# A change to a kernel

A Trainium2 kernel in raw Bass. Each change is traced through the code before it is run; then its result is given, and at the end why.

## The inputs

From the reference program:

~~~python
D_MODEL = 1024
BATCH = 1
SEQ = 512
DEPTH = 1
D_MIX = D_MODEL
DN_WIDTH = D_MIX // 2
DN_HEAD_K = 128
DN_HEAD_V = 128
DN_HEADS = DN_WIDTH // DN_HEAD_V
CONV_WIDTH = 4
CHUNK = 64
DF_WIDTH = D_MIX - DN_WIDTH
DF_HEAD_QK = 64
DF_HEAD_V = 2 * DF_HEAD_QK
DF_HEADS = DF_WIDTH // DF_HEAD_V
Q_BLOCK = 128
EPS = 1e-6
DN_QK = DN_HEADS * DN_HEAD_K
DN_V = DN_HEADS * DN_HEAD_V
DF_QK = DF_HEADS * 2 * DF_HEAD_QK
DF_V = DF_HEADS * DF_HEAD_V
COL_SIZES = (DN_QK, DN_QK, DN_V, DN_V, DN_HEADS, DN_HEADS, DF_QK, DF_QK, DF_V, DF_V)
IN_COLS = sum(COL_SIZES)
COL_OFFSETS = tuple(int(o) for o in np.cumsum(COL_SIZES)[:-1])
N_META = 16
D_FF = 2816
RET_HEADS = 4
RET_DK = 256
RET_DV = 512
RET_CHUNK = 128
ATT_HEADS = 8
ATT_DH = 128
IDX_HEADS = 8
IDX_DH = 64
TOPK_MAX = 256
DSA_QBLOCK = 32
ROPE_THETA = 10000.0
RET_QK = RET_HEADS * RET_DK
RET_V = RET_HEADS * RET_DV
ATT_W = ATT_HEADS * ATT_DH
IDX_Q = IDX_HEADS * IDX_DH
D_IN = sum(IN_SPLITS)
_drawn_inputs = setup_inputs
def setup_inputs(seed=0):
    out = dict(first_inputs(seed))
    for name, value in second_inputs(seed + 1).items():
        if name != "x":
            out[name + "_2"] = value
    return out
def setup_inputs(seed=0):
    import zlib
    import numpy as np
    out = dict(_drawn_inputs(seed))
    spreads = {}
    factors = {'q_gain': 2.765,
     'k_gain': 3.041,
     'lambda_q1': 8.0,
     'lambda_k1': 8.0,
     'lambda_k2': 21.64,
     'df_out_gain': 2.93,
     'ffn1_norm_2': 5.893,
     'mix_norm_2': 4.23,
     'ffn2_norm_2': 7.811,
     'final_norm_2': 8.269,
     'lambda_q2': 3.98}
    for name, (base, spread) in spreads.items():
        noise = np.random.default_rng([zlib.crc32(name.encode()), seed]).standard_normal(out[name].shape)
        drawn = base * np.exp(spread * noise) if base else spread * noise
        out[name] = __import__('jax').numpy.asarray(drawn.astype(out[name].dtype))
    for name, factor in factors.items():
        out[name] = (out[name] * factor).astype(out[name].dtype)
    return out
~~~

## The kernel

This version passes the check below. Parts that the changes do not touch are left out, as marked.

~~~python
from contextlib import ExitStack
import numpy as np
import concourse.bass as bass
from concourse import mybir
F32 = mybir.dt.float32
F32R = mybir.dt.float32r
ALU = mybir.AluOpType
ACT = mybir.ActivationFunctionType
AX = mybir.AxisListType
P = 128
D = 1024
KD = D // P
T = 512
M = 16
TT = M + T
HALF = TT // 2
TQ = slice(M, TT)
NQ = T // P
# ... lines 19 to 36 left out
ATT_H = 8
K_TOP = 128
SLOTS = 4
RING = 4
LO_PIECES = 4
SQUARES_BEFORE_LAST = 1 + KD + 2 * 2 * KD + RET_H * 8
LAST_COLS = [(0, 256), (256, T)]
# ... lines 44 to 46 left out
def results():
    r = []
    add = lambda key, blocks=0: r.append((key, blocks))
# ... lines 50 to 63 left out
        for key in aside_results(point):
# ... lines 65 to 114 left out
        for key, blocks in done_beside(s):
            add(key, blocks)
    for key, blocks in done_beside(IX_STEPS):
        add(key, blocks)
# ... lines 119 to 130 stand in the diff
        add(("ao", j), 1)
    for hd in range(RET_H):
        if hd:
# ... lines 134 to 184 left out
    for count, first, last in STRETCHES:
# ... lines 186 to 203 left out
HO_POINT = {**{n: POINTS * (n + 1) + 2 for n in range(NQ - 1)}, **{4 + j: DF_START + 8 * j + 15 for j in range(3)}}
# ... lines 205 to 210 left out
def norm_at(p, stage):
    return [i for i in range(8) if norm_point(i) + stage == p]
# ... lines 213 to 228 left out
ATT_STEPS = ATT_H * NQ
PAIR_STEPS = 2 * NQ
# ... lines 231 to 240 left out
HEADS_EARLY = ATT_H - 2
def att_step(s):
    pair, r = divmod(s, PAIR_STEPS)
    return pair, r % 2, r // 2
def att_head(s):
    pair, j, _ = att_step(s)
# ... lines 247 to 253 left out
    for key, _ in projection_keys(g):
# ... lines 255 to 272 left out
        cost, places, before = sum(u[3] for u in todo), PAIR_STEPS, 0
# ... lines 274 to 284 left out
ROTATED = [k for k, _ in RESULTS if k[0] in ("ik", "iq", "aq", "ak")]
TURNED = {k: i + 1 for i, k in enumerate(ROTATED)}
PLACE = {}
# ... lines 288 to 335 left out
BLOCK = {}
# ... lines 337 to 339 left out
    BLOCK[_key] = _b
# ... lines 341 to 351 left out
BLOCKS = _b
BLOCKS_PADDED = -(-BLOCKS // RING) * RING
# ... lines 354 to 379 left out
N_KEPT = CONST["causal"][1]
# ... lines 381 to 406 left out
class Own:
    def __init__(self, engine, sem):
        self.engine, self.sem, self.count, self.last = engine, sem, 0, None
    def own(self, ins):
        self.count += 1
        ins.then_inc(self.sem, 1)
        self.last = (self.sem, self.count)
    def sig(self, ins, sem, value):
        ins.then_inc(sem, 1)
        self.last = (sem, value)
    def sync(self):
        self.engine.wait_ge(*self.last)
def build(nc, w_dram, x_dram, meta_dram, const_dram, small_dram, rot_dram, dec_dram, out_dram):
    with ExitStack() as ctx:
        def sb(name, shape, dt=F32, scope=ctx):
            return scope.enter_context(nc.sbuf_tensor(name, shape, dt))
        def sem(name):
            return ctx.enter_context(nc.semaphore(name))
        w_raw = [sb(f"w_raw{i}", [P, 1024]) for i in range(RING)]
        w_hi = [sb(f"w_hi{i}", [P, 1024], F32R) for i in range(RING)]
        w_lo = [sb(f"w_lo{i}", [P, 1024], F32R) for i in range(RING)]
        h = sb("h", [P, KD, TT])
        const = sb("const", [P, N_KEPT])
# ... lines 430 to 433 left out
        xt = [sb(f"xt{i}", [P, TT]) for i in range(2)]
# ... lines 435 to 448 left out
        with ExitStack() as scope:
            fb = lambda name, shape, dt=F32, scope=scope: sb(name, shape, dt, scope)
            qkv = fb("qkv", [P, 12, T])
            dsz = fb("dsz", [P, 4, T])
            dqk = fb("dqk", [P, 8, T])
            dv = fb("dv", [P, NQ, T])
            with ExitStack() as after:
                mixed_hi = fb("mixed_hi", [P, KD, T], F32R, after)
                mixed_lo = fb("mixed_lo", [P, KD, T], F32R, after)
            state0 = fb("state", [P, 4, P])
            work = [fb(f"dn_{name}", [P, 4, P]) for name in DN_WORK[:-2]]
            work += [x[:, 0:T].rearrange("p (h c) -> p h c", h=4) for x in xt]
            Sx = [[fb(f"score{i}{c}", [P, T]) for c in range(2)] for i in range(2)]
            Pm = [Sx[i][0] for i in range(2)]
            PTs = fb("prob_t", [P, T])
            sz = qkv[:, 4:12, 0:2 * P].rearrange("p (a j) t -> p a j t", a=2)
            mx = [fb(f"mx{i}", [P, 2]) for i in range(2)]
            sums_ = [fb(f"sum{i}", [P, 2]) for i in range(2)]
            ab = fb("ab", [P, NQ, 8])
            tA = fb("tA", [P, NQ, 4])
            tB = fb("tB", [P, NQ, 4])
            beta = fb("beta", [P, NQ, 4])
            g = fb("g", [P, NQ, 4])
            g_chunk = fb("g_chunk", [P, 2, NQ, 4])
            nea = fb("nea", [P, 4])
            sm = fb("sm", [P, 4, NQ, 4])
# ... lines 475 to 480 stand in the diff
            f_lo = sb("f_lo", [P, KF, TT], F32R, scope)
        with ExitStack() as mix:
            mb = lambda name, shape, dt=F32, scope=mix: sb(name, shape, dt, scope)
            x2_hi = mb("x2_hi", [P, KD, TT], F32R)
            x2_lo = mb("x2_lo", [P, KD, TT], F32R)
            with ExitStack() as scope:
                aq = [mb("aq0", [P, 2, T], F32, scope)]
# ... lines 488 to 491 left out
            ga = ya[:GATES_KEPT] + [buffer[:, 0:T] for buffer in (*xt, rs[GATE_RS])]
            xm = mb("few_tokens", [P, KD, 48], F32R)
            with ExitStack() as att:
                with ExitStack() as scope:
                    iq = mb("iq", [P, 4, T], F32, scope)
                aq += [mb("aq1", [P, 2, T], F32, att)]
                av += [mb("av1", [P, NQ, 2 * P], F32, att)]
                ak = [mb(f"ak{i}", [P, 2, TT], F32, att) for i in range(2)]
# ... lines 500 to 502 left out
                with ExitStack() as scope:
                    ix_rot = mb("ix_rot", [P, 2, TT], F32, scope)
                    ik = mb("ik", [P, T], F32, scope)
                    iw = mb("iw", [P, NQ, 8], F32, scope)
# ... lines 507 to 540 left out
        s_lo = sem("w_lo_made")
        s_used = sem("w_block_used")
        s_res = sem("result_ready")
# ... lines 544 to 562 left out
        s_da = sem("delta_scalar")
        s_df = sem("diff_vector")
        s_dfp = sem("diff_prob")
        s_dfa = sem("diff_scalar")
        s_rot = sem("rotated_copy")
# ... lines 568 to 573 stand in the diff
        s_afp = sem("att_prob")
        s_afa = sem("att_scalar")
        s_athi = sem("att_hi_made")
        s_avm = sem("meta_values_low")
# ... lines 578 to 596 left out
        rv_lo, rvm = y_lo, const[:, CAUSAL:N_KEPT]
# ... lines 598 to 602 left out
        rs0, squares0 = dsz[:, 0, :], [dqk[:, k, :] for k in range(KD)]
# ... lines 604 to 618 left out
        def wait_result(eng, key):
            kind, value = READY[key]
            eng.wait_ge({"used": s_used, "summed": s_sqd, "result": s_res}[kind], value)
        def evac_at(key):
            bank, n, count = PLACE[key]
            return s_evac[bank, n], count
        def wait_evac(eng, key):
            eng.wait_ge(*evac_at(key))
        def slot(key):
            bank, n, _ = PLACE[key]
            return psum[bank // 2][:, bank % 2 * 512:(bank % 2 + n) * 512]
        DT, qg, AT, N, U, Tm, Ns_a, Ns_b, Z, kdec, kbg, u = work
# ... lines 631 to 638 left out
        def _(sp):
# ... lines 640 to 646 left out
            sp.dma_start(const[:, CAUSAL:N_KEPT], const_dram[:, CAUSAL:N_KEPT]).then_inc(s_small, 16)
            sp.dma_start(const1[:], const_dram[:, N_KEPT:N_CONST]).then_inc(s_small, 16)
            sp.dma_start(h[:, :, 0:M], meta_dram).then_inc(s_small, 16)
            with sp.Fori(1, BLOCKS_PADDED // RING) as i:
                for j in range(RING):
                    sp.wait_ge(s_lo, i * (RING * LO_PIECES) + LO_PIECES * (j + 1 - RING))
                    sp.dma_start(w_raw[j][:], w_dram[i, j]).then_inc(s_raw[j], 16)
            for a, (c0, c1) in enumerate(LAST_COLS):
                for k0, k1 in STORES[a][:1] if a == len(LAST_COLS) - 1 else STORES[a]:
                    sp.wait_ge(s_y, out_made(a, k1))
                    sp.dma_start(out_dram[:, k0:k1, c0:c1], h[:, k0:k1, M + c0:M + c1]).then_inc(s_out, 16)
        @block.scalar
        def _(act):
            A = Own(act, s_a)
            made = {"w": 0, "sq": 0, "rs": 0, "x": 0, "table": None}
            def w_split(upto):
                while made["w"] < min(upto + 1, BLOCKS_PADDED):
                    b = made["w"]
                    act.wait_ge(s_raw[b % RING], 16 * (b // RING + 1))
                    if b >= RING:
                        act.wait_ge(s_used, b - RING + 1)
                    nc.scalar.activation(w_hi[b % RING][:], w_raw[b % RING][:], ACT.Copy).then_inc(s_hi, 1)
                    made["w"] += 1
            def ahead(key, blocks=1):
                w_split(BLOCK[key] + blocks - 1 + RING - 1)
            def squares(srcs):
                for src in srcs:
# ... lines 674 to 677 left out
                    nc.scalar.activation(square[q % 2][:, 0:w], src, ACT.Square).then_inc(s_sq, 1)
# ... lines 679 to 684 left out
            def rsqrt(key, scale, w):
# ... lines 686 to 692 left out
                if w == T:
                    src, dst = slot(key)[:, 0:T], rs0 if key == ("norm", 0) else rs[r % 2][:, 0:T]
                else:
                    src = slot(key)[:].rearrange("p (a c) -> p a c", a=2)[:, :, 0:HALF]
                    dst = rs[r % 2][:].rearrange("p (a c) -> p a c", a=2)
# ... lines 698 to 708 left out
            def copy_out(key, dst, func=ACT.Copy, w=T):
                wait_result(act, key)
                src = slot(key)[:, 0:w] if w != TT else ps_all(key)
                A.sig(nc.scalar.activation(halves(dst) if w == TT else dst, src, func), *evac_at(key))
            def ffn(i, c0):
# ... lines 714 to 718 left out
                def w_next(b, g, per):
                    b += RING - 1
                    act.wait_ge(s_raw[b % RING], g * (16 * per // RING) + 16 * (b // RING + 1))
                    act.wait_ge(s_used, g * per + (b - RING + 1))
                    nc.scalar.activation(w_hi[b % RING][:], w_raw[b % RING][:], ACT.Copy).then_inc(s_hi, 1)
                made["table"] = None
                def pair(g, first):
                    for j in range(2):
                        gk = ("gate", i, first + j)
                        w_next(b0 + 2 * (first + j), g, 4)
# ... lines 729 to 731 left out
                        w_next(b0 + 2 * (first + j) + 1, g, 4)
                        act.wait_ge(s_xt, g * 2 + (m0 + first + j + 1))
                        nc.scalar.activation(f_hi[:, g * 2 + (first + j), c0:TT], xt[j][:, c0:TT], ACT.Copy).then_inc(s_xhi, 1)
                pair(0, 0)
                with act.Fori(0, KF // 2 - 1) as g:
                    pair(g, 2)
                made["x"] += KF
                made["w"] += 2 * KF
                b1 = BLOCK[("down", i, 0)]
                assert made["w"] == b1 + RING - 1
                if i == 1:
                    for j in range(KD + 1):
                        if j < KD:
                            w_split(b1 + 3 * j + RING - 1)
                        if j:
                            wait_evac(act, ("down", i, j - 1))
                            nc.scalar.activation(x_hi[:, j - 1, :], h[:, j - 1, :], ACT.Copy, scale=sml("mix_gain", j - 1)).then_inc(s_uhi, 1)
                        if j < KD:
                            w_split(b1 + 3 * j + 2 + RING - 1)
                else:
                    nc.scalar.preload_act_table_set(LN_EXP)
                    for j in range(KD - 1):
# ... lines 754 to 759 stand in the diff
                    wait_evac(act, ("down", i, 6))
            for i in range(4):
                act.dma_start(h[:, 2 * i:2 * i + 2, TQ], x_dram[:, 2 * i:2 * i + 2]).then_inc(s_x[i], 16)
                if i == 0:
                    act.dma_start(small[:], small_dram).then_inc(s_gain, 16)
            act.dma_start(const[:, 0:CAUSAL], const_dram[:, 0:CAUSAL]).then_inc(s_const, 16)
# ... lines 766 to 768 left out
            for k in range(KD):
                if k % 2 == 0:
                    act.wait_ge(s_x[k // 2], 16)
                nc.scalar.activation(mixed_hi[:, k, :], h[:, k, TQ], ACT.Copy, scale=sml("norm_gain", k)).then_inc(s_uhi, 1)
                if k == 0:
                    act.wait_ge(s_half, 16)
                    nc.scalar.activation(w_hi[0][:, 0:512], w_raw[0][:, 0:512], ACT.Copy).then_inc(s_halfhi, 1)
                elif k == 1:
                    act.wait_ge(s_raw[0], 16)
                    nc.scalar.activation(w_hi[0][:, 512:1024], w_raw[0][:, 512:1024], ACT.Copy).then_inc(s_hi, 1)
                    made["w"] = 1
            for k in range(KD):
                if k in (0, 2):
                    w_split(1 + k // 2)
                nc.scalar.activation(squares0[k], h[:, k, TQ], ACT.Square).then_inc(s_sq, 1)
            made["sq"] = KD
            w_split(RING - 1)
# ... lines 786 to 789 left out
            for j in range(8):
                key = ("qkv", j)
                w_split(BLOCK[key] + RING)
# ... lines 793 to 810 left out
            A.own(nc.scalar.activation(beta[:], ab[:, :, 0:4], ACT.Exp, scale=-1.0))
            A.sync()
            A.own(nc.scalar.activation(tA[:], tA[:], ACT.Ln, bias=1.0))
            A.sig(nc.scalar.activation(nea[:], sml("a_log", 0, 4), ACT.Exp), s_da, 1)
# ... lines 815 to 817 left out
            w_split(BLOCK[ASIDE_DENSE[0]] + RING - 1)
# ... lines 819 to 822 left out
            def dsig(ins):
                da[0] += 1
                A.sig(ins, s_da, da[0])
            point = [FIRST_POINT]
            def aside():
# ... lines 828 to 831 left out
                for key in ASIDE_DENSE:
                    if dense_done(key) == p:
# ... lines 834 to 841 left out
                        src, dst = slot(key)[:, 0:T], (dsz if name == "dz" else dqk)[:, j % 8, :]
                        if name == "z":
                            src, dst = src.rearrange("p (a t) -> p a t", a=2), sz[:, :, j, :]
# ... lines 845 to 856 stand in the diff
                    A.sync()
                    squares([dqk[:, i, :]])
                for i, first in HO_POINT.items():
                    if p == first - 1 and i < 4:
                        A.sync()
                        squares_chunk(i)
                    elif p == first - 1:
# ... lines 864 to 957 left out
            def rotate(key, half, w, heads=None):
                i = rot[0]
                wait_result(act, key)
                if i >= 2:
                    act.wait_ge(s_turned, i - 1)
# ... lines 963 to 975 left out
            for j in range(4):
# ... lines 977 to 979 left out
                if j == 0:
                    act.wait_ge(s_turned, TURNED[("ik",)])
# ... lines 982 to 985 left out
            def projected(key):
# ... lines 987 to 995 left out
                else:
                    act.wait_ge(s_turned, len(ROTATED))
# ... lines 998 to 1047 left out
            act.wait_ge(s_used, BLOCK[("av", ATT_H // 2 - 1, 1)] + 2)
# ... lines 1049 to 1058 left out
            for hd in range(RET_H):
# ... lines 1060 to 1062 left out
                for j in range(1 if hd else 2, 4):
# ... lines 1064 to 1067 left out
                    dst = square[j % 2][:, 0:T] if j < 2 else square[j % 2][:]
# ... lines 1069 to 1102 left out
                w_split(BLOCK[("rg", hd, 3)] + 1 + 3)
# ... lines 1104 to 1122 left out
            for a, (c0, c1) in enumerate(LAST_COLS):
                key = ("norm", 4 + a)
                wait_result(act, key)
                part = rs[0][:, c0:c1]
# ... lines 1127 to 1133 stand in the diff
                act.dma_start(out_dram[:, k0:k1, c0:c1], h[:, k0:k1, M + c0:M + c1]).then_inc(s_out, 16)
            act.wait_ge(s_out, 16 * sum(len(stores) for stores in STORES))
        @block.vector
        def _(dve):
            V = Own(dve, s_v)
            made = {"rs": 0, "x": 0, "acc": 0}
            def split(makers, c0=0, k0=0, hi=x_hi, lo=x_lo, ks=None):
                d0 = c0 if hi is x_hi else 0
                ks = ks or range(k0, k0 + len(makers))
                def low(m, k):
                    dve.wait_ge(s_xhi, m + 1)
                    V.sig(nc.vector.tensor_tensor(lo[:, k, d0:], xt[m % 2][:, c0:TT],
                                                  hi[:, k, d0:].bitcast(F32), ALU.subtract), s_xlo, m + 1)
                for i, maker in enumerate(makers):
# ... lines 1148 to 1150 left out
                    maker(xt[m % 2][:, c0:TT], m)
# ... lines 1152 to 1155 left out
            def model_norm(gain, c0):
                r = made["rs"]
                dve.wait_ge(s_rs, r + 1)
                split([lambda dst, m, k=k: V.sig(nc.vector.scalar_tensor_tensor(
                    dst, h[:, k, c0:TT], sml(gain, k), rs[r % 2][:, 0:TT - c0], ALU.mult, ALU.mult), s_xt, m + 1)
                    for k in range(KD)], c0)
# ... lines 1162 to 1171 stand in the diff
            V.sig(nc.vector.memset(eps[:], EPS), s_eps, 1)
            V.sig(nc.vector.memset(square[0][:, 0:T], 0.0), s_warm, 1)
            dve.wait_ge(s_gain, 16)
            for k in range(KD):
# ... lines 1176 to 1178 left out
                nc.vector.scalar_tensor_tensor(mixed_lo[:, k, :], h[:, k, TQ], sml("norm_gain", k), mixed_hi[:, k, :].bitcast(F32),
# ... lines 1180 to 1187 left out
            def normed(k):
# ... lines 1189 to 1191 left out
                V.sig(nc.vector.scalar_tensor_tensor(xt[m % 2][:, M:TT], h[:, k, TQ], sml("norm_gain", k), rs0, ALU.mult, ALU.mult),
                      s_xt, m + 1)
                made["x"] += 1
            def normed_low(k):
                dve.wait_ge(s_xhi, k + 1)
                V.sig(nc.vector.tensor_tensor(x_lo[:, k, M:TT], xt[k % 2][:, M:TT], x_hi[:, k, M:TT].bitcast(F32), ALU.subtract),
                      s_xlo, k + 1)
            def head_norm(i):
                r = made["rs"]
                dve.wait_ge(s_rs, r + 1)
                if i < 8:
                    t, gain, const_s = qkv[:, i, :], (P ** -0.5 if i < 4 else 1.0), None
                    V.sig(nc.vector.scalar_tensor_tensor(t, t, gain, rs[r % 2][:, 0:T], ALU.mult, ALU.mult), s_rsd, r + 1)
                else:
                    t = dqk[:, i - 8, :]
                    gain = sml("q_gain" if i < 12 else "k_gain")
                    V.sig(nc.vector.scalar_tensor_tensor(t, t, gain, rs[r % 2][:, 0:T], ALU.mult, ALU.mult), s_rsd, r + 1)
                    if i < 12:
                        V.sync()
                        V.own(nc.vector.tensor_scalar(t, t, 64 ** -0.5, None, ALU.mult))
                made["rs"] += 1
# ... lines 1213 to 1218 stand in the diff
                if j == 0:
                    dve.wait_ge(s_rs, 1)
                    dve.sem_inc(s_rsd, 1)
                    made["rs"] += 1
                V.own(nc.vector.tensor_tensor(ps[:, 0:T], ps[:, 0:T], rs0, ALU.mult))
# ... lines 1224 to 1234 left out
                if 3 <= j < 3 + KD:
                    normed(j - 3)
                if 4 <= j:
# ... lines 1238 to 1248 stand in the diff
            V.sync()
            V.own(nc.vector.tensor_scalar(tA[:], g[:], -1.0, None, ALU.mult))
            V.sync()
# ... lines 1252 to 1254 left out
            for i in norms_after(12):
                head_norm(i)
            dve.wait_ge(s_da, 1)
# ... lines 1258 to 1274 left out
            def per_head(name):
                return K(name).unsqueeze(1).broadcast_to([P, 4, P])
            point = [FIRST_POINT]
            def head_scaled(i, dst):
                r = made["rs"]
                dve.wait_ge(s_rs, r + 1)
                V.sig(nc.vector.scalar_tensor_tensor(dst, dqk[:, i - 4, :], sml("df_gain"), rs[r % 2][:, 0:T], ALU.mult, ALU.mult),
# ... lines 1282 to 1285 left out
                dve.wait_ge(s_rs, r + 1)
                o = qkv[:, 0:4, n * P:n * P + P]
                V.sig(nc.vector.scalar_tensor_tensor(o, o, sml("dn_gain"), heads(rs[r % 2][:, 0:T]), ALU.mult, ALU.mult), s_rsd, r + 1)
                made["rs"] += 1
# ... lines 1290 to 1302 stand in the diff
                if s is not None:
                    j, n, i = s // NQ, s % NQ, s % 2
                    w = (n + 1) * P
                    key = ("S", j, n)
# ... lines 1307 to 1342 left out
            for n in range(NQ):
# ... lines 1344 to 1354 left out
                V.own(nc.vector.tensor_scalar(DT[:], DTt[:], 0.0, None, ALU.min))
# ... lines 1356 to 1360 left out
                dve.wait_ge(s_da, 2 + 2 * n + 1)
                V.sync()
                V.own(nc.vector.tensor_tensor(N[:], N[:], DTt[:], ALU.mult))
                V.sync()
                V.own(nc.vector.tensor_tensor(Tm[:], N[:], per_head("join0"), ALU.mult))
                V.sync()
# ... lines 1367 to 1376 stand in the diff
                wait_evac(dve, ("gcb", n))
                dsig(nc.vector.tensor_tensor(qg[:], qkv[:, 0:4, tok], EG[:], ALU.mult), "qg", n)
                aside()
                for l in range(5):
# ... lines 1381 to 1383 left out
                    if l < 4:
                        dsig(nc.vector.tensor_tensor(Ns[(l + 1) % 2][:], N[:], per_head(f"join{l + 2}"), ALU.mult), f"Ns{l + 1}", n)
# ... lines 1386 to 1427 left out
            def head_out(i):
                def maker(dst, m):
                    src = qkv[:, i, :] if i < 4 else dqk[:, i - 4, :] if i in HO_POINT else dst
# ... lines 1431 to 1444 left out
                    if i < 4:
                        src, dst = (x.rearrange("p (a t) -> p a t", a=2) for x in (src, dst))
# ... lines 1447 to 1489 left out
            def ffn(i, c0):
# ... lines 1491 to 1496 left out
                def pair(g, first):
                    for j in range(2):
# ... lines 1499 to 1504 left out
                        dve.wait_ge(s_used, g * 4 + (b0 + 2 * f + 1))
                        nc.vector.tensor_tensor(qq, psg, nn, ALU.mult).then_inc(evac_in(gate, g)[0], 1)
                        dve.wait_ge(s_used, g * 4 + (b0 + 2 * f + 2))
# ... lines 1508 to 1526 left out
                def down(key, j, c, hw):
# ... lines 1528 to 1530 left out
                    src = slot(key)[:, 0:hw]
                    if hw == TT:
                        hh, src = halves(hh), ps_all(key)
# ... lines 1534 to 1557 left out
                def out_part(a, i):
                    k0, k1 = OUT_PARTS[a][i]
                    c0, c1 = LAST_COLS[a]
# ... lines 1561 to 1569 left out
                def last_down(a):
                    c0, c1 = LAST_COLS[a]
# ... lines 1572 to 1589 left out
            def rotated(key, table, dst, w, rows=slice(0, P)):
# ... lines 1591 to 1593 left out
                src = slot(key)[:, 0:T] if w == T else ps_all(key)
# ... lines 1595 to 1727 left out
            for hd in range(RET_H):
# ... lines 1729 to 1794 left out
                def ret_out(d):
                    def maker(dst, m):
# ... lines 1797 to 1799 left out
                        src = ret_y[:, d, :]
# ... lines 1801 to 1830 left out
        def _(pe):
            done = {"sq": 0, "acc": 0}
            def begin(key):
                for last in FREE[key]:
                    wait_evac(pe, last)
                return slot(key)
            def mm(out, lhsT, rhs, start, stop):
                return nc.tensor.matmul(out, lhsT, rhs, start=start, stop=stop)
# ... lines 1839 to 1855 left out
            def total(key, n, w):
# ... lines 1857 to 1861 left out
                else:
                    for a in range(2):
                        m = mm(ps[:, a * 512:a * 512 + HALF], K("ones"), square[1][:, a * HALF:a * HALF + HALF], True, True)
                m.then_inc(s_res, 1)
            def dense(key, parts, x=(x_hi, x_lo), made_before=None, order=range(KD), made=s_xlo, halfway=None):
                ps = begin(key)
                b = BLOCK[key]
                if b >= RING:
                    pe.wait_ge(s_lo, LO_PIECES * (b + 1))
                w = (w_hi[b % RING], w_lo[b % RING])
                for i, k in enumerate(order):
                    if halfway and i == KD // 2:
                        halfway()
                    if made_before is not None:
                        pe.wait_ge(made, made_before + i + 1)
                    if b < RING:
                        pe.wait_ge(s_lo, LO_PIECES * b + k * LO_PIECES // KD + 1)
                    for o0, c0, c1 in parts:
                        m = mm3(ps[:, o0:o0 + c1 - c0], (w[0][:, k * P:k * P + P], w[1][:, k * P:k * P + P]),
                                (x[0][:, k, c0:c1], x[1][:, k, c0:c1]), i == 0, i == KD - 1)
                m.then_inc(s_used, 1)
            SEQ = [(0, M, TT)]
            ALL = [(0, 0, HALF), (512, HALF, TT)]
            pe.wait_ge(s_warm, 1)
            for _ in range(WARMING):
                mm(slot(("norm", 0))[:, 0:T], square[0][:, 0:P], square[0][:, 0:T], True, True)
            unscaled = (mixed_hi, mixed_lo)
            def norm_sum():
                pe.wait_ge(s_const, 16)
                pe.wait_ge(s_acc, 1)
                mm(begin(("norm", 0))[:, 0:T], K("ones"), squares0[0], True, True).then_inc(s_res, 1)
                done["acc"] = 1
            for j in range(12):
                dense(("qkv", j), [(0, 0, T)], unscaled, made_before=0 if j == 0 else None, made=s_ulo,
# ... lines 1896 to 1911 stand in the diff
            ps = begin(("lam",))
            mm(ps[:, 0:2], K("ones")[0:64], lamt[0:64, 0:2], True, True).then_inc(s_res, 1)
            def four(key, f):
                ps = begin(key)
                for hd in range(4):
                    m = f(ps[:, hd * P:hd * P + P], hd)
                m.then_inc(s_res, 1)
            point = [FIRST_POINT]
            def aside():
                p = point[0]
                point[0] += 1
                for key, u in [unit for at, unit in zip(DENSE_POINTS, ASIDE_UNITS) if at == p]:
                    if u == 0:
                        begin(key)
                        if key[0] == "dv":
                            begin(("dv", 0))
                    b = BLOCK[key] + u // 8
                    if u % 8 == 0:
                        pe.wait_ge(s_lo, LO_PIECES * (b + 1))
                    w = (w_hi[b % RING], w_lo[b % RING])
# ... lines 1932 to 1940 left out
                    if u % 8 == 7:
                        m.then_inc(s_used, 1)
                for i in norm_at(p, 1):
# ... lines 1944 to 1950 left out
                if s is not None:
# ... lines 1952 to 1956 left out
                    m.then_inc(s_res, 1)
                e = df_at(p, 2)
                if e is not None:
# ... lines 1960 to 1964 left out
                    m.then_inc(s_res, 1)
                e = df_at(p, 3)
                if e is not None:
# ... lines 1968 to 1972 left out
                    m.then_inc(s_res, 1)
# ... lines 1974 to 1979 left out
            m.then_inc(s_res, 1)
            aside()
            for n in range(NQ):
# ... lines 1983 to 2014 left out
                for c in range(2):
# ... lines 2016 to 2023 left out
                    if c:
# ... lines 2025 to 2031 left out
                        m.then_inc(s_res, 1)
# ... lines 2033 to 2037 left out
            def out_part(j, first, last):
                key, b = ("wo", j), BLOCK[("wo", j)]
                if first == 0:
                    begin(key)
                    pe.wait_ge(s_lo, LO_PIECES * (b + 1))
# ... lines 2043 to 2048 left out
                if last == KD:
                    m.then_inc(s_used, 1)
# ... lines 2051 to 2061 left out
            def ffn(i, parts):
# ... lines 2063 to 2066 left out
                def pair(g, first):
                    for j in range(4):
# ... lines 2069 to 2074 left out
                        pe.wait_ge(s_lo, g * (4 * LO_PIECES) + LO_PIECES * (b + 1))
# ... lines 2076 to 2081 left out
                        m.then_inc(s_used, 1)
# ... lines 2083 to 2089 left out
                def down(j, g, key, parts, used=True, beside=None):
# ... lines 2091 to 2095 left out
                    for q in range(3):
# ... lines 2097 to 2099 left out
                        pe.wait_ge(s_lo, g * (12 * LO_PIECES) + LO_PIECES * (b + 1))
# ... lines 2101 to 2107 left out
                        if used:
                            m.then_inc(s_used, 1)
# ... lines 2110 to 2117 left out
                def part_sum(a, last):
                    c0, c1 = LAST_COLS[a]
# ... lines 2120 to 2122 left out
                    if last:
                        m.then_inc(s_res, 1)
                for a, (c0, c1) in enumerate(LAST_COLS):
# ... lines 2126 to 2132 left out
                    if not final:
                        m.then_inc(s_res, 1)
# ... lines 2135 to 2141 left out
            def wide(keys):
                sl = [begin(k) for k in keys]
                b = BLOCK[keys[-1]]
                for i in range(4):
                    pe.wait_ge(s_lo, LO_PIECES * (b + i + 1))
# ... lines 2147 to 2156 left out
                    m.then_inc(s_used, 1)
# ... lines 2158 to 2166 left out
            def att_out(j, first, last):
                key, b = ("ao", j), BLOCK[("ao", j)]
                if first == 0:
                    begin(key)
                    pe.wait_ge(s_lo, LO_PIECES * (b + 1))
                w = (w_hi[b % RING], w_lo[b % RING])
                for k in range(first, last):
                    wait_evac(pe, ("AV", max(s for s in range(ATT_STEPS) if att_head(s) == k)))
                    m = mm3(slot(key)[:, 0:T], (w[0][:, k * P:k * P + P], w[1][:, k * P:k * P + P]),
                            (att_hi[:, k, :], att_lo[:, k, :]), k == 0, k == KD - 1)
                if last == KD:
                    m.then_inc(s_used, 1)
            def unit(key, n, k, _):
# ... lines 2180 to 2182 left out
                if key[0] != "av":
# ... lines 2184 to 2186 left out
                    if k == 0:
                        begin(key)
                        pe.wait_ge(s_lo, LO_PIECES * (b + 1))
# ... lines 2190 to 2192 left out
                    if k == KD - 1:
                        m.then_inc(s_used, 1)
                    return
                if k == 0 and n % NQ == 0:
                    begin(key)
                b = BLOCK[("av", key[1], 1)] + k // 4
                if n == 0:
                    pe.wait_ge(s_lo, LO_PIECES * (b + 1))
                a = slice(k % 4 * 256, k % 4 * 256 + 256)
                if n == NQ:
                    pe.wait_ge(s_xm, 3)
                    m = few_rows(slot(key)[:, 0:256], k, (w_hi[b % RING][:, a], w_lo[b % RING][:, a]))
                    if k % 4 == 3:
                        m.then_inc(s_used, 1)
# ... lines 2207 to 2209 left out
                m = mm3(out, (x2_hi[:, k, tk], x2_lo[:, k, tk]), (w_hi[b % RING][:, a], w_lo[b % RING][:, a]), k == 0, k == KD - 1)
                if (n, k) == (NQ - 1, KD - 1):
                    m.then_inc(s_res, 1)
# ... lines 2213 to 2215 left out
            for s in range(IX_STEPS):
                n, j = 1 + s // 4, s % 4
                pe.wait_ge(s_turned, TURNED["iq", j])
                ps = begin(("is", n, j))
                for a in range(2):
                    r = slice(64 * a, 64 * a + 64)
                    m = mm(ps[:, a * 512:a * 512 + (n + 1) * P], iq[r, j, n * P:n * P + P], ik[r, 0:(n + 1) * P], True, True)
                m.then_inc(s_res, 1)
                for piece in beside(s):
                    unit(*piece)
            for piece in beside(IX_STEPS):
                unit(*piece)
# ... lines 2228 to 2233 stand in the diff
                    if e % PAIR_STEPS == 0:
                        wait_evac(pe, ("av", pair, 0))
                        wait_evac(pe, ("av", pair, 1))
                    wait_evac(pe, ("AP", e))
                    ps = begin(("AV", e))
                    mm(ps[:, 0:P], avm[pair % 2][:, j * P:j * P + P], At[i][:, 0:P], True, False)
                    for kt in range(n + 1):
                        m = mm(ps[:, 0:P], av[pair % 2][:, kt, j * P:j * P + P], At[i][:, (kt + 1) * P:(kt + 2) * P], False, kt == n)
                    m.then_inc(s_res, 1)
                if 2 <= s < ATT_STEPS + 2:
                    e = s - 2
                    n, i = att_step(e)[2], e % 2
                    pe.wait_ge(s_afp, e + 1)
                    ps = begin(("AP", e))
# ... lines 2248 to 2262 stand in the diff
                if s in (ATT_STEPS, ATT_STEPS + 1):
                    first = HEADS_EARLY // 2 * (s - ATT_STEPS)
                    att_out(OUT_EARLY, first, first + HEADS_EARLY // 2)
            for j in range(KD):
                att_out(j, HEADS_EARLY if j <= OUT_EARLY else 0, KD)
            for hd in range(RET_H):
                if hd:
                    dense(("rq", hd, 1), SEQ, (x2_hi, x2_lo))
                for j in range(2):
                    dense(("rk", hd, j), ALL, (x2_hi, x2_lo))
                wide([("rv", hd, i) for i in range(3)])
                dense(("rg", hd, 0), SEQ, (x2_hi, x2_lo))
                pe.wait_ge(s_rqklo, 4 * hd + 4)
                for kt in range(NQ + 1):
                    ps = begin(("rs", hd, kt))
# ... lines 2278 to 2282 left out
                    m.then_inc(s_res, 1)
                dense(("rg", hd, 1), SEQ, (x2_hi, x2_lo))
# ... lines 2285 to 2288 left out
                for d in range(4):
                    ps = begin(("ry", hd, d))
# ... lines 2291 to 2297 left out
                    m.then_inc(s_res, 1)
# ... lines 2299 to 2302 left out
                for j in range(KD):
# ... lines 2304 to 2306 left out
                    pe.wait_ge(s_lo, LO_PIECES * (b + 1))
# ... lines 2308 to 2312 left out
                    m.then_inc(s_used if j % 2 else s_res, 1)
# ... lines 2314 to 2321 left out
        def _(pool):
            def low(j, p):
                piece = slice(p * 1024 // LO_PIECES, (p + 1) * 1024 // LO_PIECES)
                nc.gpsimd.tensor_tensor(w_lo[j][:, piece], w_raw[j][:, piece], w_hi[j][:, piece].bitcast(F32),
                                        ALU.subtract).then_inc(s_lo, 1)
# ... lines 2327 to 2455 left out
~~~

## The check

Each version is built for the chip and then run in the instruction-level simulator with its race detector on. The run must end, and the outputs must be finite and agree with the reference within bounds. A version can fail by a data race, a semaphore race, a deadlock, NaN or inf, wrong values, a read of memory that it has not written, or a refusal by the build. The simulator fills memory that was never written with NaN and refuses most reads of bytes that still belong to an earlier tile.

## Change 1, to the kernel above

~~~diff
--- before.py
+++ after.py
@@ -119,12 +119,12 @@
     for j in range(KD):
         add(("ga", j), 1)
     for s in range(ATT_STEPS + 3):
+        if s < ATT_STEPS:
+            add(("AS", s))
         if s >= 3:
             add(("AV", s - 3))
         if 2 <= s < ATT_STEPS + 2:
             add(("AP", s - 2))
-        if s < ATT_STEPS:
-            add(("AS", s))
         for key, blocks in filled(s):
             add(key, blocks)
     for j in range(KD):
@@ -475,6 +475,7 @@
             esm = fb("esm", [P, 4, NQ, 4])
             cb = fb("cb", [P, NQ, 4])
             lamt = fb("lamt", [P, 8])
+            gate_parts = fb("gate_parts", [P, KD, 16], F32R)
             const1 = fb("const1", [P, N_CONST - N_KEPT])
         with ExitStack() as scope:
             f_hi = sb("f_hi", [P, KF, TT], F32R, scope)
@@ -568,6 +569,7 @@
         s_turned = sem("queries_keys_rotated")
         s_ixt = sem("indexer_tables")
         s_few = sem("few_rows_read")
+        s_gatew = sem("gate_parts_packed")
         s_ik = sem("indexer_keys_copied")
         s_relud = sem("relu_used")
         s_af = sem("att_vector")
@@ -754,6 +756,7 @@
                         w_split(b1 + 3 * j + 3 + RING - 1)
                         act.wait_ge(s_acc, SQUARES_BEFORE_LAST + 2 * j + 1)
                         nc.scalar.activation(h[:, j, TQ], h[:, j, TQ], ACT.Copy, scale=sml("final_gain", j)).then_inc(s_gained, 1)
+                    w_split(BLOCKS_PADDED - 1)
                 act.wait_ge(s_xhi, made["x"])
                 if i == 1:
                     wait_evac(act, ("down", i, 7))
@@ -845,12 +848,14 @@
                         A.sig(nc.scalar.activation(dst, src, ACT.Copy), *evac_at(key))
                 w_split(BLOCK[ASIDE_DENSE[0]] + aside_blocks(p + 1) + RING - 1)
                 all_squares(p)
+                head_rsqrts(p)
                 exps(p)
             def rsqrts(p):
                 for i in norm_at(p, 2):
                     rsqrt(("hn", 8 + i), 1.0 / 64, T)
+            def head_rsqrts(p):
                 for i, first in HO_POINT.items():
-                    if p == first + 2:
+                    if p == first + 1:
                         rsqrt(("ho", i), 1.0 / P, T)
             def all_squares(p):
                 for i in norm_at(p, -1):
@@ -1127,7 +1132,6 @@
                 A.sig(nc.scalar.activation(part, slot(key)[:, 0:c1 - c0], ACT.Ln, bias=eps[:, 0:1], scale=1.0 / D), *evac_at(key))
                 A.sync()
                 A.sig(nc.scalar.activation(part, part, ACT.Exp, scale=-0.5), s_rs, made["rs"] + a + 1)
-            w_split(BLOCKS_PADDED - 1)
             a, (c0, c1) = len(LAST_COLS) - 1, LAST_COLS[-1]
             for k0, k1 in STORES[a][1:]:
                 act.wait_ge(s_y, out_made(a, k1))
@@ -1162,10 +1166,10 @@
                 V.sync()
                 dve.sem_inc(s_rsd, 1)
                 made["rs"] += 1
-            def few(name, key, scale, dst):
+            def few(name, key, scale, dst, rows=8):
                 wait_result(dve, key)
                 V.sync()
-                V.sig(nc.vector.tensor_tensor(dst[0:8, 0:T], slot(key)[0:8, 0:T], scale[0:8], ALU.mult), s_few, {"ab": 1, "iw": 2}[name])
+                V.sig(nc.vector.tensor_tensor(dst[0:rows, 0:T], slot(key)[0:rows, 0:T], scale[0:rows], ALU.mult), s_few, {"ab": 1, "iw": 2}[name])
                 if name == "ab":
                     V.sync()
                     dve.sem_inc(evac_at(key)[0], 1)
@@ -1213,6 +1217,12 @@
             V.own(nc.vector.tensor_tensor(lamt[0:64, 0:1], sml("lq1")[0:64], sml("lk1")[0:64], ALU.mult))
             V.sig(nc.vector.tensor_tensor(lamt[0:64, 1:2], sml("lq2")[0:64], sml("lk2")[0:64], ALU.mult), s_df, 1)
             for j in range(12):
+                if j == 11:
+                    b = BLOCK[("ab",)]
+                    dve.wait_ge(s_lo, LO_PIECES * (b + 1))
+                    for i, w in enumerate((w_hi, w_lo)):
+                        rows = w[b % RING][:].rearrange("p (k c) -> p k c", k=KD)[:, :, 0:8]
+                        nc.vector.tensor_copy(gate_parts[:, :, 8 * i:8 * i + 8], rows).then_inc(s_gatew, 1)
                 key = ("qkv", j)
                 wait_result(dve, key)
                 ps = slot(key)
@@ -1238,11 +1248,14 @@
                     normed_low(j - 4)
                 for i in norms_after(j):
                     head_norm(i)
-            few("ab", ("ab",), rs0, xt[0])
+            few("ab", ("ab",), rs0, xt[0], 16)
             key = ("ab_t",)
             wait_result(dve, key)
             dve.wait_ge(s_small, 48)
-            V.sig(nc.vector.tensor_copy(ab[:].rearrange("p n c -> p (n c)"), slot(key)[:, 0:NQ * 8]), *evac_at(key))
+            turned = slot(key)[:, 0:NQ * 16].rearrange("p (n c) -> p n c", c=16)
+            V.own(nc.vector.tensor_copy(ab[:], turned[:, :, 0:8]))
+            V.sync()
+            V.sig(nc.vector.tensor_tensor(ab[:], turned[:, :, 8:16], ab[:], ALU.add), *evac_at(key))
             V.sync()
             dtb = sml("dt_bias", 0, 4).unsqueeze(1).broadcast_to([P, NQ, 4])
             V.own(nc.vector.tensor_tensor(g[:], ab[:, :, 4:8], dtb, ALU.add))
@@ -1290,13 +1303,13 @@
             def aside():
                 p = point[0]
                 point[0] += 1
-                for i in norm_at(p, 3):
-                    head_norm(8 + i)
                 for i, first in HO_POINT.items():
                     if p == first + 3 and i < 4:
                         chunk_scaled(i)
                     elif p == first + 3:
                         head_scaled(i, dqk[:, i - 4, :])
+                for i in norm_at(p, 3):
+                    head_norm(8 + i)
                 if p < DF_START or (p - DF_START) % 2 == 0:
                     return
                 s = df_at(p, 0)
@@ -1367,10 +1380,10 @@
                 dsig(nc.vector.scalar_tensor_tensor(Tm[:], Tm[:], -1.0, per_head("ident"), ALU.mult, ALU.add), "T", n)
                 dsig(nc.vector.tensor_tensor(Ns[0][:], N[:], per_head("join1"), ALU.mult), "Ns0", n)
                 aside()
+                dve.wait_ge(s_da, 2 + 2 * n + 2)
+                V.own(nc.vector.tensor_tensor(DT[:], DT[:], per_head("tri"), ALU.mult))
                 wait_result(dve, ("U0", n))
                 V.sig(nc.vector.tensor_copy(U[:].rearrange("p h c -> p (h c)"), slot(("U0", n))[:, 0:T]), *evac_at(("U0", n)))
-                dve.wait_ge(s_da, 2 + 2 * n + 2)
-                V.own(nc.vector.tensor_tensor(DT[:], DT[:], per_head("tri"), ALU.mult))
                 wait_result(dve, ("A0", n))
                 V.sync()
                 V.sig(nc.vector.tensor_tensor(AT[:], heads(slot(("A0", n))[:, 0:T]), DT[:], ALU.mult), *evac_at(("A0", n)))
@@ -1896,16 +1909,21 @@
                       halfway=norm_sum if j == 2 else None)
                 for i in norms_after(j):
                     sums(("hn", i), 1, T)
-            def few_t(name, count, src):
+            def few_t(name, count, src, r=8):
                 pe.wait_ge(s_few, count)
                 ps = begin((name + "_t",))
                 for n in range(NQ):
-                    m = nc.tensor.transpose(ps[:, n * 8:n * 8 + 8], src[0:8, n * P:n * P + P], const[0:8, 0:8])
+                    m = nc.tensor.transpose(ps[:, n * r:n * r + r], src[0:r, n * P:n * P + P], const[0:r, 0:r])
                 m.then_inc(s_res, 1)
-            dense(("ab",), [(0, 0, T)], unscaled)
+            ps = begin(("ab",))
+            pe.wait_ge(s_gatew, 2)
+            for k in range(KD):
+                mm(ps[0:16, 0:T], gate_parts[:, k, :], mixed_hi[:, k, :], k == 0, False)
+                m = mm(ps[0:16, 0:T], gate_parts[:, k, :], mixed_lo[:, k, :], False, k == KD - 1)
+            m.then_inc(s_used, 1)
             for i in norms_after(12):
                 sums(("hn", i), 1, T)
-            few_t("ab", 1, xt[0])
+            few_t("ab", 1, xt[0], 16)
             pe.wait_ge(s_xlo, KD)
             pe.wait_ge(s_small, 48)
             pe.wait_ge(s_df, 1)
@@ -2228,6 +2246,15 @@
             for j in range(KD):
                 dense(("ga", j), SEQ, (x2_hi, x2_lo))
             for s in range(ATT_STEPS + 3):
+                if s < ATT_STEPS:
+                    pair, j, n = att_step(s)
+                    if n == 0:
+                        pe.wait_ge(s_turned, max(TURNED["aq", pair, j], TURNED["ak", pair, j]))
+                    w = M + (n + 1) * P
+                    ps = begin(("AS", s))
+                    for o, c0, c1 in (ALL if w == TT else [(0, 0, w)]):
+                        m = mm(ps[:, o:o + c1 - c0], aq[pair % 2][:, j, n * P:n * P + P], ak[pair % 2][:, j, c0:c1], True, True)
+                    m.then_inc(s_res, 1)
                 if s >= 3:
                     e = s - 3
                     (pair, j, n), i = att_step(e), e % 2
@@ -2248,15 +2275,6 @@
                     nc.tensor.transpose(ps[0:M, 0:P], Ax[i][:, 0:M], K("ident"))
                     for kt in range(n + 1):
                         m = nc.tensor.transpose(ps[:, (kt + 1) * P:(kt + 2) * P], Ax[i][:, M + kt * P:M + kt * P + P], K("ident"))
-                    m.then_inc(s_res, 1)
-                if s < ATT_STEPS:
-                    pair, j, n = att_step(s)
-                    if n == 0:
-                        pe.wait_ge(s_turned, max(TURNED["aq", pair, j], TURNED["ak", pair, j]))
-                    w = M + (n + 1) * P
-                    ps = begin(("AS", s))
-                    for o, c0, c1 in (ALL if w == TT else [(0, 0, w)]):
-                        m = mm(ps[:, o:o + c1 - c0], aq[pair % 2][:, j, n * P:n * P + P], ak[pair % 2][:, j, c0:c1], True, True)
                     m.then_inc(s_res, 1)
                 for piece in FILL.get(s, []):
                     unit(*piece)
~~~

### Trace

1. The hunks, in order.
- `results()`: `("AS", s)` is listed before `("AV", s-3)` and `("AP", s-2)`.
- New SBUF `gate_parts` [P, 8, 16] F32R, 512 bytes per partition, and new semaphore `s_gatew`.
- ACT: `w_split(BLOCKS_PADDED - 1)` moves from the tail into the else branch of `ffn`.
- ACT: the "ho" `rsqrt` moves from `first + 2` to `first + 1`, between `all_squares` and `exps` in the aside.
- DVE: `few` takes `rows`. Two copies fill `gate_parts` at `j == 11`. "ab" uses 16 rows, and `ab` is made by a copy and an add.
- DVE aside: "ho" scaling comes before `head_norm`.
- DVE: the `DT` times `tri` product comes before the U0 copy.
- PE: `few_t` takes `r`, the "ab" product reads `gate_parts`, and AS goes first in each attention step.

2. Where does `gate_parts` lie? `mixed_hi` and `mixed_lo` take 2 × 8 × 512 × 4 = 32768 bytes and leave their scope before `state`. After them come `state` (2048), ten `work` tiles (`work` unpacks into 12 names, two of them views of `xt`; 20480), four score tiles (8192) and `prob_t` (2048): 32768 exactly. Then come `mx` and the other small tiles, and `gate_parts` after `lamt`. So the bytes written at `j == 11` are not those of `mixed_hi` or `mixed_lo`, which PE still reads. The growth is 512 bytes.

3. Are the packed bytes ready? DVE does `dve.wait_ge(s_lo, LO_PIECES * (b + 1))`. Pool raises `s_lo` with the subtractions that read `w_hi` and write `w_lo`, so all four pieces of block b being done covers both halves. The view `"p (k c) -> p k c"` with k = 8 gives c = 128, and columns 0:8 of each are the eight outputs that the old `dense` put into rows 0:8. The copies fill columns 0:8 with high parts and 8:16 with low parts. Every column that PE reads is written.

4. Can the ring slot be refilled under the copies? ACT refills a slot after `s_used` reaches b + 1, which the last "ab" matmul raises. That matmul comes after `pe.wait_ge(s_gatew, 2)`, which both DVE copies must raise. The slot is safe, and no other increment of `s_gatew` is printed.

5. Does `j == 11` deadlock? DVE now waits for the "ab" block before it handles qkv 11. With one block per qkv result, "ab" is block 12, whose `w_hi` needs `s_used` of 9, that is, qkv 8 finished by PE. PE goes on through qkv 11 without needing DVE's turn 11. ACT's loop reaches block 11 at j = 7 through `w_split(BLOCK[key] + RING)`. The lines that split block 12 are left out, and no printed line makes them await DVE's turn 11. The question stays open there, with nothing against it.

6. Are the "ab" values right? Rows 0:8 gather Whi·xhi + Whi·xlo, and rows 8:16 gather Wlo·xhi + Wlo·xlo. The first matmul starts and the last stops one group over the same rows and bank. `mixed_lo` was awaited in qkv 0. `few` scales 16 rows by `rs0`, which spans all partitions, into `xt[0][0:16]`. The last `normed_low` reading `xt[0]` is k = 6 at j = 10, earlier on the queue. Four transposes with a 16 × 16 corner of `const` yield 64 columns in 16-wide groups. DVE copies 0:8, syncs, and adds 8:16. The add has one PSUM input and one SBUF input, which meets the PSUM page of the Trainium skill: a second PSUM input would read as zeros. The evacuation signal sits on the add, the last reader. The sum equals the old three-term product plus a tiny low-low term.

7. Is `DT` complete before `AT`? After the change `V.last` is the U0 copy's evacuation signal, not the `DT` product's, so `V.sync()` waits for the copy. The `DT` product precedes that copy on the same queue. The Trainium skill's VectorE page states that the next op does not start until the pipe empties, and also that this alone is no read-after-write guarantee; here a wait on a later op's completion stands between. The same queue covers two `lamt` writes by one `s_df` increment. The ACT write of `DT` is awaited by `s_da` at 2 + 2n + 2, which moved with the product.

8. Do the `rs` counters still match? Let a norm have point np. ACT does its `rsqrt` at np + 2, and "ho" late in the aside at first + 1. "ho" precedes if first + 1 < np + 2, that is, first <= np. This takes `rsqrts` to run before `head_rsqrts` within one aside; its call is not printed. DVE puts "ho" at first + 3 ahead of norms at np + 3, so it precedes if first + 3 <= np + 3, the same condition. The swap of DVE's two loops is what makes the tie first = np agree. PE's point for the "ho" sum is left out; squares at `first - 1` leave time for a sum by `first + 1`. A wait on `s_rsd` for rs slot r - 2 is also hidden.

9. Does the earlier `w_split` hang? It follows the loop over j = 0..6, whose last call already asks for b1 + 24 when j = 6. The down blocks are b1 to b1 + 23. If these are the last, any padding blocks run at most to b1 + 26, needing `s_used` of b1 + 23, that is, blocks up to b1 + 22 used by the last down product. The operands of that product are made earlier, and the printed `s_gained` increments for j <= 6 are before the call. Whether PE's second column part needs a bank that ACT frees in the final norm rests on left-out lines; none printed says so.

10. Does AS going first block? PE order per step is AS(s), AV(s-3), AP(s-2), FILL, and `results()` now lists exactly that, so `PLACE` and `FREE` follow the real order. These keys carry no blocks, so `BLOCK` is unchanged. Of AS, AV and AP, at s = 0 only AS runs; at s = 16, AS(16), AV(13), AP(14); at s = ATT_STEPS + 2 only AV. AP(s-2) needs `s_afp` of s - 1, made from AS(s-2), so it does not need AS(s). AS(s) may wait for a bank freed by an earlier step, or for `s_turned` from fills up to step s - 1. A cycle would need DVE or ACT to free that bank or finish that rotation only after AS(s), AV(s-3) or AP(s-2). Those consumer lines are left out.

11. Forecast: the printed lines should pass. The riskiest new access is the DVE read of the weight ring for `gate_parts`, closed by `pe.wait_ge(s_gatew, 2)` ahead of the matmul that raises `s_used`. The residual risk is a hang from the AS reordering or the early `w_split`, in lines not printed.

Verdict before the run: it passes the check (chance of passing: 75 in 100).

### Result

The version passed the check.

## Why change 1 passed

A near version failed with a data race:

~~~text
PsumBankConflict: PSUM bank conflict (core 0): Activation READ(slot3) and the earlier PE WRITE(slot3) both use PSUM bank 6, partitions 0-31, and nothing orders them: the earlier instruction is PE instruction #5413 and engine Activation is only synchronized with PE instructions through #5411.
Prior Instruction I-8943 :  PE Matmult out=[dt.float32@slot3_set+128:[[1024, 128], [1, 128]]] in=[dt.float32@const_set:[[768, 128], [1, 128]], dt.float32@att_score0_set+16:[[528, 128], [1, 128]]] start_tensor_calc=True stop_tensor_calc=True is_transpose=True tile_size=(128, 128) tile_position=(0, 0)  update:S[result_ready]++1
[cut]
~~~

From that version to this one:

~~~diff
--- before.py
+++ after.py
@@ -120,10 +120,10 @@
         add(("ga", j), 1)
     for s in range(ATT_STEPS + 3):
+        if s < ATT_STEPS:
+            add(("AS", s))
         if s >= 3:
             add(("AV", s - 3))
         if 2 <= s < ATT_STEPS + 2:
             add(("AP", s - 2))
-        if s < ATT_STEPS:
-            add(("AS", s))
         for key, blocks in filled(s):
             add(key, blocks)
~~~

The place that could most easily have broken is the attention loop. Each of AS, AV and AP ends in `m.then_inc(s_res, 1)` on one shared semaphore, and a consumer's `wait_result` waits for a number taken from `READY[key]`. The number is right only if `results()` lists the keys in the order in which PE issues them. PE now issues AS(s), AV(s-3), AP(s-2), and the moved `add(("AS", s))` gives that same order.

The near version still listed AV, AP, AS. At s = 2, where AV is absent, AP(0) then held the count that AS(2) raises. A wait for AP(0) passed once AS(2) was done, with the transposes unfinished. The message fits: the prior instruction is a transpose from `att_score0`, the last of its group, raising `result_ready`, at #5413, and Activation is synchronized only through #5411. That leaves the two transposes of an n = 0 step uncovered, with AS or AV as #5411; that this is AP(0) at s = 2 is likely. How `READY` is computed from the list is left out, but the one-hunk difference shows that it follows it. The rule on counts comes from the code; the PSUM page of the Trainium skill says that two engines in one bank and quadrant must be ordered. The near version on a chip: not run.

The trace in hindsight. The deciding step is 10, which set PE's order beside the order in `results()` and found them equal. It drew from this only that "`PLACE` and `FREE` follow the real order", and did not name the `s_res` counts in `READY`, which is what the near version broke. Steps 5, 8, 9 and 10 rested in part on left-out lines: the split of the "ab" block, the call of `rsqrts`, the banks in the final norm, and the consumers of AS. The pass settles their doubts for the simulator: no hang at `j == 11`, none from the earlier `w_split`, none from AS going first, and rs slots that agree.

To carry over. When matmul groups that share one counting semaphore are reordered, check that the table from which the waits take their numbers lists the groups in the new issue order, group by group, for the first steps too.
